# mLSTM head: value projections, scores and weighted-value sums interleaved across the tensor, scalar and vector engines

A Trainium2 kernel in raw Bass, reviewed for correctness before it was run.

## The reference

~~~python
import math
import jax, jax.numpy as jnp
from jax import lax
import numpy as np
D_MODEL = 2048
BATCH = 1
SEQ = 512
DEPTH = 1
CHUNK = 64
EPS = 1e-6
SSM_WIDTH = D_MODEL // 4
SSM_GROUP = 16
SSM_GROUPS = SSM_WIDTH // SSM_GROUP
SSM_STATE = 64
MLSTM_WIDTH = D_MODEL - SSM_WIDTH
MLSTM_HEADS = 4
MLSTM_HEAD_DIM = MLSTM_WIDTH // MLSTM_HEADS
CONV_WIDTH = 4
PEER_HEADS = 8
PEER_QUERY_DIM = 256
PEER_NKEYS = 128
PEER_TOPK = 16
PEER_EXPERTS = PEER_NKEYS * PEER_NKEYS
PEER_TOKEN_BLOCK = 128
IN_SPLITS = (SSM_WIDTH, MLSTM_WIDTH, MLSTM_WIDTH, MLSTM_HEADS, MLSTM_HEADS, D_MODEL, D_MODEL)
IN_WIDTH = sum(IN_SPLITS)
IN_OFFSETS = tuple(int(o) for o in np.cumsum(IN_SPLITS)[:-1])
kernel_name = 'hybrid_s5_mlstm_peer_block'
def rmsnorm(x, g):
    xf = x.astype(jnp.float32)
    y = xf * lax.rsqrt(jnp.mean(xf * xf, axis=-1, keepdims=True) + EPS)
    return (y * g.astype(jnp.float32)).astype(x.dtype)
def s5_branch(u, lam_re, lam_im, log_dt, b_re, b_im, c_re, c_im, d_skip, w_glu):
    bsz, seq, _ = u.shape
    f32 = jnp.float32
    uf = u.astype(f32).reshape(bsz, seq, SSM_GROUPS, SSM_GROUP)
    lam = lax.complex(lam_re.astype(f32), lam_im.astype(f32))
    dt = jnp.exp(log_dt.astype(f32))[:, None]
    a_bar = jnp.exp(lam * dt)
    b_bar = ((a_bar - 1.0) / lam)[..., None] * lax.complex(b_re.astype(f32), b_im.astype(f32))
    bu = jnp.einsum('gph,bsgh->bsgp', b_bar, uf.astype(jnp.complex64))
    a_full = jnp.broadcast_to(a_bar, bu.shape)
    def combine(left, right):
        a_l, b_l = left
        a_r, b_r = right
        return a_r * a_l, a_r * b_l + b_r
    _, states = lax.associative_scan(combine, (a_full, bu), axis=1)
    c = lax.complex(c_re.astype(f32), c_im.astype(f32))
    y = jnp.real(jnp.einsum('ghp,bsgp->bsgh', c, states)) + d_skip.astype(f32).reshape(SSM_GROUPS, SSM_GROUP) * uf
    y = jax.nn.gelu(y.reshape(bsz, seq, SSM_WIDTH)).astype(u.dtype)
    val, gate = jnp.split(y @ w_glu, 2, axis=-1)
    return val * jax.nn.sigmoid(gate)
def causal_conv(x, w, b):
    seq = x.shape[1]
    xp = jnp.pad(x, ((0, 0), (CONV_WIDTH - 1, 0), (0, 0)))
    out = b
    for j in range(CONV_WIDTH):
        out = out + xp[:, j:j + seq] * w[j]
    return out
def _to_chunks(t):
    b, s = t.shape[:2]
    t = t.reshape((b, s // CHUNK, CHUNK) + t.shape[2:])
    t = jnp.swapaxes(t, 2, 3)
    return jnp.moveaxis(t, 1, 0)
def mlstm_chunkwise(q, k, v, i_pre, logf):
    bsz, seq, nh, dk = q.shape
    dv = v.shape[-1]
    f32 = jnp.float32
    causal = jnp.tril(jnp.ones((CHUNK, CHUNK), dtype=bool))
    def step(carry, inp):
        c_prev, n_prev, m_prev = carry
        qc, kc, vc, ic, fc = inp
        bcum = jnp.cumsum(fc, axis=-1)
        log_w = bcum[..., :, None] - bcum[..., None, :] + ic[..., None, :]
        log_w = jnp.where(causal, log_w, -jnp.inf)
        log_inter = bcum + m_prev[..., None]
        m_t = jnp.maximum(log_inter, jnp.max(log_w, axis=-1))
        w = jnp.exp(log_w - m_t[..., None])
        inter = jnp.exp(log_inter - m_t)
        sw = jnp.einsum('bhtd,bhsd->bhts', qc, kc) * w
        num = jnp.einsum('bhts,bhse->bhte', sw, vc) + inter[..., None] * jnp.einsum('bhed,bhtd->bhte', c_prev, qc)
        den = jnp.sum(sw, axis=-1) + inter * jnp.einsum('bhd,bhtd->bht', n_prev, qc)
        h = num / jnp.maximum(jnp.abs(den), jnp.exp(-m_t))[..., None]
        b_last = bcum[..., -1]
        m_new = m_t[..., -1]
        w_end = jnp.exp(b_last[..., None] - bcum + ic - m_new[..., None])
        decay = jnp.exp(b_last + m_prev - m_new)
        c_new = decay[..., None, None] * c_prev + jnp.einsum('bhs,bhse,bhsd->bhed', w_end, vc, kc)
        n_new = decay[..., None] * n_prev + jnp.einsum('bhs,bhsd->bhd', w_end, kc)
        return (c_new, n_new, m_new), h
    init = (jnp.zeros((bsz, nh, dv, dk), f32), jnp.zeros((bsz, nh, dk), f32), jnp.zeros((bsz, nh), f32))
    xs = (_to_chunks(q), _to_chunks(k), _to_chunks(v), _to_chunks(i_pre), _to_chunks(logf))
    _, hs = lax.scan(step, init, xs)
    hs = jnp.swapaxes(jnp.moveaxis(hs, 0, 1), 2, 3)
    return hs.reshape(bsz, seq, nh, dv)
def mlstm_branch(xm, z, i_raw, f_raw, conv_w, conv_b, w_q, w_k, w_v, b_i, b_f, mh_gain, skip, w_proj):
    bsz, seq, _ = xm.shape
    f32 = jnp.float32
    heads = lambda t: t.reshape(bsz, seq, MLSTM_HEADS, MLSTM_HEAD_DIM)
    xc = jax.nn.silu(causal_conv(xm, conv_w, conv_b))
    q = jnp.einsum('bshd,hde->bshe', heads(xc), w_q).astype(f32)
    k = (jnp.einsum('bshd,hde->bshe', heads(xc), w_k) * MLSTM_HEAD_DIM ** -0.5).astype(f32)
    v = jnp.einsum('bshd,hde->bshe', heads(xm), w_v).astype(f32)
    i_pre = (i_raw + b_i).astype(f32)
    logf = jax.nn.log_sigmoid((f_raw + b_f).astype(f32))
    h = mlstm_chunkwise(q, k, v, i_pre, logf)
    h = jax.nn.sigmoid(heads(z).astype(f32)) * h
    mu = jnp.mean(h, axis=-1, keepdims=True)
    var = jnp.mean(jnp.square(h - mu), axis=-1, keepdims=True)
    h = ((h - mu) * lax.rsqrt(var + EPS)).reshape(bsz, seq, MLSTM_WIDTH)
    h = h * mh_gain.astype(f32) + skip.astype(f32) * xc.astype(f32)
    return h.astype(xm.dtype) @ w_proj
def peer(h, w_query, key1, key2, expert_u, expert_v):
    bsz, seq, d = h.shape
    n_tok = bsz * seq
    hk = PEER_HEADS * PEER_TOPK
    t = h.reshape(n_tok, d)
    qr = (t @ w_query).reshape(n_tok, PEER_HEADS, PEER_QUERY_DIM)
    q1, q2 = jnp.split(qr, 2, axis=-1)
    s1 = jnp.einsum('thd,hnd->thn', q1, key1).astype(jnp.float32)
    s2 = jnp.einsum('thd,hnd->thn', q2, key2).astype(jnp.float32)
    v1, i1 = lax.top_k(s1, PEER_TOPK)
    v2, i2 = lax.top_k(s2, PEER_TOPK)
    cand = (v1[..., :, None] + v2[..., None, :]).reshape(n_tok, PEER_HEADS, PEER_TOPK * PEER_TOPK)
    cand_idx = (i1[..., :, None] * PEER_NKEYS + i2[..., None, :]).reshape(n_tok, PEER_HEADS, PEER_TOPK * PEER_TOPK)
    top_s, pos = lax.top_k(cand, PEER_TOPK)
    experts = jnp.take_along_axis(cand_idx, pos, axis=-1)
    gates = jax.nn.softmax(top_s, axis=-1).astype(h.dtype)
    def block(args):
        tb, eb, gb = args
        u = jnp.take(expert_u, eb, axis=0)
        act = jax.nn.gelu(jnp.einsum('ted,td->te', u, tb)) * gb
        vv = jnp.take(expert_v, eb, axis=0)
        return jnp.einsum('te,ted->td', act, vv)
    nb = n_tok // PEER_TOKEN_BLOCK
    out = lax.map(block, (t.reshape(nb, PEER_TOKEN_BLOCK, d),
                          experts.reshape(nb, PEER_TOKEN_BLOCK, hk),
                          gates.reshape(nb, PEER_TOKEN_BLOCK, hk)))
    return out.reshape(bsz, seq, d)
def setup_inputs(seed: int = 0) -> dict:
    key = jax.random.key(seed)
    keys = jax.random.split(key, 40)
    cnt = [0]
    f32 = jnp.float32
    def nk():
        cnt[0] += 1
        return keys[cnt[0] - 1]
    def nrm(shape, scale):
        return jax.random.normal(nk(), shape, f32) * scale
    L = DEPTH
    G, P, H = SSM_GROUPS, SSM_STATE, SSM_GROUP
    hd = MLSTM_HEAD_DIM
    half = PEER_QUERY_DIM // 2
    return {
        'x': nrm((BATCH, SEQ, D_MODEL), 1.0),
        'norm1_g': 1.0 + nrm((L, D_MODEL), 0.02),
        'w_in': nrm((L, D_MODEL, IN_WIDTH), D_MODEL ** -0.5),
        'lam_re': -0.5 + nrm((L, G, P), 0.01),
        'lam_im': jnp.pi * jnp.arange(P, dtype=f32) + nrm((L, G, P), 0.01),
        'log_dt': jax.random.uniform(nk(), (L, G), f32, math.log(1e-3), math.log(1e-1)),
        'b_re': nrm((L, G, P, H), (2 * H) ** -0.5),
        'b_im': nrm((L, G, P, H), (2 * H) ** -0.5),
        'c_re': nrm((L, G, H, P), (2 * P) ** -0.5),
        'c_im': nrm((L, G, H, P), (2 * P) ** -0.5),
        'd_skip': nrm((L, SSM_WIDTH), 1.0),
        'w_glu': nrm((L, SSM_WIDTH, 2 * D_MODEL), SSM_WIDTH ** -0.5),
        'conv_w': nrm((L, CONV_WIDTH, MLSTM_WIDTH), 0.5),
        'conv_b': nrm((L, MLSTM_WIDTH), 0.02),
        'w_q': nrm((L, MLSTM_HEADS, hd, hd), hd ** -0.5),
        'w_k': nrm((L, MLSTM_HEADS, hd, hd), hd ** -0.5),
        'w_v': nrm((L, MLSTM_HEADS, hd, hd), hd ** -0.5),
        'b_i': nrm((L, MLSTM_HEADS), 0.1),
        'b_f': jnp.linspace(3.0, 6.0, MLSTM_HEADS, dtype=f32) + nrm((L, MLSTM_HEADS), 0.1),
        'mh_gain': 1.0 + nrm((L, MLSTM_WIDTH), 0.02),
        'mlstm_skip': 1.0 + nrm((L, MLSTM_WIDTH), 0.02),
        'w_mlstm_out': nrm((L, MLSTM_WIDTH, D_MODEL), MLSTM_WIDTH ** -0.5),
        'w_out': nrm((L, D_MODEL, D_MODEL), D_MODEL ** -0.5),
        'norm2_g': 1.0 + nrm((L, D_MODEL), 0.02),
        'w_query': nrm((L, D_MODEL, PEER_HEADS * PEER_QUERY_DIM), D_MODEL ** -0.5),
        'key1': nrm((L, PEER_HEADS, PEER_NKEYS, half), half ** -0.5),
        'key2': nrm((L, PEER_HEADS, PEER_NKEYS, half), half ** -0.5),
        'expert_u': nrm((L, PEER_EXPERTS, D_MODEL), D_MODEL ** -0.5),
        'expert_v': nrm((L, PEER_EXPERTS, D_MODEL), (PEER_HEADS * PEER_TOPK) ** -0.5),
        'norm_f_g': 1.0 + nrm((D_MODEL,), 0.02),
    }
def reference(x, norm1_g, w_in, lam_re, lam_im, log_dt, b_re, b_im, c_re, c_im, d_skip, w_glu,
              conv_w, conv_b, w_q, w_k, w_v, b_i, b_f, mh_gain, mlstm_skip, w_mlstm_out, w_out,
              norm2_g, w_query, key1, key2, expert_u, expert_v, norm_f_g):
    h = x
    for l in range(DEPTH):
        hn = rmsnorm(h, norm1_g[l])
        proj = hn @ w_in[l]
        u_ssm, xm, z, i_raw, f_raw, g_a, g_b = jnp.split(proj, IN_OFFSETS, axis=-1)
        y_a = s5_branch(u_ssm, lam_re[l], lam_im[l], log_dt[l], b_re[l], b_im[l],
                        c_re[l], c_im[l], d_skip[l], w_glu[l])
        y_b = mlstm_branch(xm, z, i_raw, f_raw, conv_w[l], conv_b[l], w_q[l], w_k[l], w_v[l],
                           b_i[l], b_f[l], mh_gain[l], mlstm_skip[l], w_mlstm_out[l])
        merged = jax.nn.sigmoid(g_a) * y_a + jax.nn.sigmoid(g_b) * y_b
        h = h + merged @ w_out[l]
        h = h + peer(rmsnorm(h, norm2_g[l]), w_query[l], key1[l], key2[l], expert_u[l], expert_v[l])
    return rmsnorm(h, norm_f_g)
_drawn_inputs = setup_inputs
def setup_inputs(seed=0):
    import zlib
    import numpy as np
    out = dict(_drawn_inputs(seed))
    spreads = {}
    factors = {'lam_re': 64.0,
     'lam_im': 40.656,
     'log_dt': 42.48,
     'b_re': 55.344,
     'b_im': 56.032,
     'c_re': 55.68,
     'c_im': 56.568,
     'conv_b': 3.374,
     'b_i': 200.0,
     'mh_gain': 17.695,
     'mlstm_skip': 31.009,
     'norm2_g': 26.517,
     'norm_f_g': 23.239}
    for name, (base, spread) in spreads.items():
        noise = np.random.default_rng([zlib.crc32(name.encode()), seed]).standard_normal(out[name].shape)
        drawn = base * np.exp(spread * noise) if base else spread * noise
        out[name] = __import__('jax').numpy.asarray(drawn.astype(out[name].dtype))
    for name, factor in factors.items():
        out[name] = (out[name] * factor).astype(out[name].dtype)
    return out
~~~

## The kernel before

This version passed the check below.

Parts that the change does not touch are left out, as marked.

~~~python
from contextlib import ExitStack
import numpy as np
import concourse.bass as bass
from concourse import mybir
ALU = mybir.AluOpType
ACT = mybir.ActivationFunctionType
AX_X = mybir.AxisListType.X
F32 = mybir.dt.float32
F32R = mybir.dt.float32r
I32 = mybir.dt.int32
U32 = mybir.dt.uint32
P = 128
T = 512
D = 2048
KC = D // P
SSM_W, ML_W, HEADS, HD = 512, 1536, 4, 384
SC, MC, HC = SSM_W // P, ML_W // P, HD // P
TB = T // P
STATE, GROUP, GROUPS = 64, 16, 32
PH, NKEY, TOPK = 8, 128, 16
EPS = 1e-6
UNIT = 2048
U_SSM, U_XM, U_Z, U_GA, U_GB = 0, 4, 16, 28, 44
U_GLU, U_QKV, U_YB, U_WO = 60, 68, 76, 92
U_HEAD = 108
U_FILL = U_HEAD + 6 * PH
U_HOT = U_FILL + 4
GROUPS_E = 32
TD = T - P
BLOCKS = TD // 32
N_UP = 4 * GROUPS_E
N_FILL, N_HOT = 4 * PH, 4 * PH + 4
N_PLAIN = N_HOT + 4 * BLOCKS
U_PLAIN = U_HOT + 4 * BLOCKS
U_DOWN = U_FILL + N_UP - N_FILL
EARLY = GROUPS_E
U_PAIR = U_DOWN + 4 * (EARLY - 1)
N_STREAM = U_PAIR + 8 * (GROUPS_E - EARLY) + 4
GROUPS_D = GROUPS_E // 2
SLOTS = PH * TOPK
BATCH = 9
O_GLU, O_QKV, O_YB, O_WO, O_UP = 60, 92, 132, 148, 164
V_G1, V_G2, V_GF, V_DSKIP, V_CW, V_CB, V_GAIN, V_SKIP = 0, 16, 32, 48, 52, 100, 112, 124
V_LRE, V_LIM, V_LDT, V_BI, V_BF, N_VEC = 136, 152, 168, 184, 185, 186
LOG2E, LN2_HI, LN2_LO = 1.4426950408889634, 0.693359375, -2.12194440e-4
ROUND = 12582912.0
HALF_PI = (1.5703125, 4.837512969970703125e-4, 7.54978995489188216e-8)
NEG_BIG = -3.0e38
S5_STEPS, ML_STEPS, PK_STEPS, PICK_STEPS = 180, 14, 67, 64
def build(nc, a, out_d):
    ctx = ExitStack()
    with ctx:
        base = (nc.sbuf_base + 63) // 64 * 64
        room = nc.sbuf_usable_end - base
        def S(name, shape, dt, kb):
            size = 4 * int(np.prod(shape[1:]))
            assert kb * 1024 + size <= room, (name, kb * 1024 + size, room)
            return nc.alloc_sbuf_tensor_at(name, shape, dt, offset=base + int(kb * 1024))
        def sem(name):
            return ctx.enter_context(nc.semaphore(name))
# ... lines 61 to 112 left out
        k_lo = S("k_lo", [P, HC, T], F32R, 114)
        v_hi = S("v_hi", [P, TB, HD], F32R, 120)
        v_lo = S("v_lo", [P, TB, HD], F32R, 126)
        p_hi = S("p_hi", [P, TB, T], F32R, 132)
        p_lo = S("p_lo", [P, TB, T], F32R, 140)
        m_bc = S("m_bc", [P, T], F32, 148)
        em_bc = S("em_bc", [P, T], F32, 150)
# ... lines 120 to 179 left out
        def bank(name):
            return ctx.enter_context(nc.psum_tensor(name, [P, T], F32))
# ... lines 182 to 184 left out
        pv = [bank("pv0"), bank("pv1")]
        heads_out = [pv[0], pv[1], st]
        qkv_bank = [mm[0], mm[1], sb_[0], sb_[1], mm[0], mm[1], mm[0], mm[1], mm[0], mm[1]]
        bank_parts = [b[:].rearrange("p (t a j) -> p t a j", t=2, a=2) for b in (pv[0], pv[1], sb_[0], sb_[1])]
# ... lines 189 to 192 left out
        spill = nc.dram_tensor("spill", (56, P, T), F32).ap()
        xc_d = nc.dram_tensor("xc_d", (MC, 2, P, T), F32R).ap()
        ya_d = nc.dram_tensor("ya_d", (KC, P, T), F32).ap()
        ev_d = nc.dram_tensor("ev_d", (NKEY * NKEY, D), F32).ap()
        gates_d = nc.dram_tensor("gates_d", (3, HEADS, T), F32).ap()
        h2_d = nc.dram_tensor("h2_d", (P, KC, T), F32).ap()
        up_d = nc.dram_tensor("up_d", (N_UP, P, T), F32).ap()
        g_d = nc.dram_tensor("g_d", (BLOCKS, P, P, 32), F32).ap()
# ... lines 201 to 219 left out
        xc_out, xc_in = [sem("xc_out0"), sem("xc_out1")], [sem("xc_in0"), sem("xc_in1")]
        xmhi_done, xmlo_done = sem("xmhi_done"), sem("xmlo_done")
        qkv_hi_done = sem("qkv_hi_done")
        s_done, en_done, ex_done = sem("s_done"), sem("en_done"), sem("ex_done")
        pf_done, phi_done, plo_done = sem("pf_done"), sem("phi_done"), sem("plo_done")
        den_done, pv_done, pv_free, hz_done = sem("den_done"), sem("pv_done"), sem("pv_free"), sem("hz_done")
        mu_done, hc_done, hsq_done, var_done = sem("mu_done"), sem("hc_done"), sem("hsq_done"), sem("var_done")
        vln_done, std_done, xs_done, hf_done, hfhi_done, hflo_done = sem("vln_done"), sem("std_done"), sem("xs_done"), sem("hf_done"), sem("hfhi_done"), sem("hflo_done")
        yl_in = [sem("yl_in0"), sem("yl_in1")]
# ... lines 229 to 290 left out
        def _(pool):
# ... lines 292 to 344 left out
            xc_src = xc_d.rearrange("c r p t -> r p c t")
            for g, cs in enumerate((slice(0, HC), slice(HC, MC))):
                for r, dst in enumerate((xc_hi, xc_lo)):
                    pool.wait_ge(proj_done, O_GLU)
                    pool.dma_start(dst[:, cs, :], xc_src[r, :, cs, :]).then_inc(xc_in[g], 16)
            def glu_block(p, b):
                pool.wait_ge(proj_free, O_GLU + 4 * p + 2 * b + 2)
# ... lines 352 to 363 left out
            def z_gate(h):
                pool.wait_ge(sz_in, 16 * h + 16)
                for c in range(HC):
                    pool.wait_ge(pv_free, 3 * h + c + 1)
                    pool.tensor_tensor(hh[:, c, :], hh[:, c, :], sz[:, c, :], ALU.mult).then_inc(hz_done, 1)
            def skips(h, blocks):
                for c in blocks:
                    pool.wait_ge(hf_done, 3 * h + c - 1 if c >= 2 else 3 * h)
                    pool.tensor_tensor(xcf[:, c % 2, :], xc_hi[:, 3 * h + c, :].bitcast(F32),
                                       xc_lo[:, 3 * h + c, :].bitcast(F32), ALU.add).then_inc(xs_done, 1)
            def xm_low(h):
                for c in range(HC):
                    pool.wait_ge(xmhi_done, 3 * h + c + 1)
                    pool.tensor_tensor(xm_lo[:, c, :], xmr[:, c, :], xm_hi[:, c, :].bitcast(F32), ALU.subtract)\
                        .then_inc(xmlo_done, 1)
            def next_xm(h):
                pool.wait_ge(xmlo_done, 3 * h + 3)
                pool.dma_start(xmr[:], xm_heads[h + 1]).then_inc(xm_in, 16)
            def head(h, first, last, before_last):
                if not first:
                    z_gate(h - 1)
                pool.wait_ge(en_done, 4 * h)
                pool.wait_ge(pv_free, 3 * h)
                pool.dma_start(m_bc[:], gates_d[1, h].partition_broadcast(P)).then_inc(bcst_in, 16)
                pool.dma_start(em_bc[:], gates_d[2, h].partition_broadcast(P)).then_inc(bcst_in, 16)
                with nc.allow_non_contiguous_dma(reason="one value a partition"):
                    pool.dma_start(gcol[:], gates_d[0, h].rearrange("(s p) -> p s", p=P)).then_inc(bcst_in, 16)
                pool.wait_ge(hz_done, 3 * h)
# ... lines 392 to 424 left out
            def add_square(r, d, buf, b):
                pool.wait_ge(qsum_done, (KC + 1) * r + d + 1)
                pool.wait_ge(sq_done, KC * (r + 1) + d + 1)
                pool.tensor_tensor(sq_sum[:], sq_sum[:], buf[:, b, :], ALU.add).then_inc(qsum_done, 1)
            pool.wait_ge(pv_free, MC)
            pool.memset(sq_sum[:], 0.0).then_inc(qsum_done, 1)
            with pool.Fori(0, KC // 2 - 1) as p:
# ... lines 432 to 509 left out
        def _(act):
# ... lines 511 to 598 left out
                act.activation(y_hi[:, c, :], dtmp[:, 0, :], ACT.Copy).then_inc(yhi_done, 1)
            act.wait_ge(bc_in, 16 * (SC + 1))
            act.wait_ge(cm_done, 16)
            act.wait_ge(ylo_done, SC)
            split_hi(U_GLU // 2, 1, (proj_done, O_GLU))
            with act.Fori(0, 4) as q:
                for k in range(2):
                    for b in range(2):
                        act.wait_ge(proj_done, O_GLU + 8 * q + 4 * k + 2 * b + 2)
                        act.wait_ge(proj_free, O_GLU + 8 * q + 4 * k + 2 * b - 2)
                        act.activation(sgt[:, b, :], (mm, pv)[b][1][:], ACT.Sigmoid).then_inc(sg_done, 1)
                    split_hi(U_GLU // 2 + q + 1, k, (proj_done, O_GLU + 8 * q + 4 * k + 4))
            def xm_high(h):
                act.wait_ge(xm_in, 16 * h + 16)
                for c in range(HC):
                    act.activation(xm_hi[:, c, :], xmr[:, c, :], ACT.Copy).then_inc(xmhi_done, 1)
            def tail_squares(h):
                for c in range(HC):
                    act.wait_ge(hc_done, 3 * h + c + 1)
                    act.activation(hsq[c], hh[:, c, :], ACT.Square).then_inc(hsq_done, 1)
            def tail_root(h):
                act.wait_ge(msd_done, h + 1)
                act.activation(rs[:], rd[:], ACT.Ln).then_inc(vln_done, 1)
                act.wait_ge(vln_done, h + 1)
                act.activation(rs[:], rs[:], ACT.Exp, scale=-0.5).then_inc(std_done, 1)
            def tail_high(h):
                for c in range(HC):
                    met()
                    act.wait_ge(hf_done, 3 * h + c + 1)
                    act.activation(xc_hi[:, 3 * h + c, :], hh[:, c, :], ACT.Copy).then_inc(hfhi_done, 1)
            def head(h, first, last):
                def qkv(j):
                    act.wait_ge(proj_done, O_QKV + 10 * h + j + 1)
                    src, scale = qkv_bank[j][:], HD ** -0.5 if 3 <= j < 6 else 1.0
                    dst = q_hi[:, j, :] if j < 3 else k_hi[:, j - 3, :] if j < 6 else v_hi[:, j - 6, :]
                    act.activation(dst, src if j < 6 else src[:, 0:HD], ACT.Copy, scale=scale).then_inc(qkv_hi_done, 1)
                def weights(s):
                    act.wait_ge(en_done, 4 * h + s + 1)
                    act.activation(ex[:, s % 2, 0:T - P * s], ex[:, s % 2, 0:T - P * s], ACT.Exp).then_inc(ex_done, 1)
                def weighted_high(s):
                    act.wait_ge(pf_done, 4 * h + s + 1)
                    act.activation(p_hi[:, s, P * s:T], pf[:, s % 2, 0:T - P * s], ACT.Copy).then_inc(phi_done, 1)
                qkv(0)
                qkv(1)
                qkv(2)
                if not first:
                    tail_squares(h - 1)
                qkv(3)
                qkv(4)
                qkv(5)
                if not first:
                    tail_root(h - 1)
                weights(0)
                weights(1)
                weighted_high(0)
                qkv(6)
                weighted_high(1)
                qkv(7)
                weights(2)
                weights(3)
                qkv(8)
                qkv(9)
                split_hi(U_QKV // 2 + h + 1, 0, (proj_done, O_QKV + 10 * h + 10))
                weighted_high(2)
                weighted_high(3)
                split_hi(U_QKV // 2 + h + 1, 1)
                if not last:
                    xm_high(h + 1)
                if not first:
                    tail_high(h - 1)
            act.wait_ge(proj_done, O_QKV)
            xm_high(0)
            head(0, True, False)
            with act.Fori(1, HEADS - 1) as h:
                head(h, False, False)
            head(HEADS - 1, False, True)
            tail_squares(HEADS - 1)
            tail_root(HEADS - 1)
            tail_high(HEADS - 1)
            def merged_high(p, k, split=True):
                if split:
                    next_hi(U_YB // 2 + p, k, (proj_done, O_YB + 2 * p + k))
                met()
                act.wait_ge(mt_done, 2 * p + k + 1)
                act.activation(mg_hi[:, 2 * p + k, :], mt[:, k, :], ACT.Copy).then_inc(mghi_done, 1)
            merged_high(0, 0, split=False)
            merged_high(0, 1)
            with act.Fori(1, KC // 2) as p:
                for k in range(2):
                    merged_high(p, k)
            act.wait_ge(key_in, 16)
            act.wait_ge(mglo_done, KC)
            act.activation(key_hi[:], key_raw[:], ACT.Copy).then_inc(khi_done, 1)
            with act.Fori(0, KC // 2) as p:
                for k in range(2):
                    next_hi(U_WO // 2 + p, k, (proj_done, O_WO + 2 * p + k))
                    act.wait_ge(qsum_done, 2 * p + k)
                    act.wait_ge(proj_free, O_WO + 2 * p + k + 1)
                    act.activation(sq[:, k, :], h2[:, 2 * p + k, :], ACT.Square).then_inc(sq_done, 1)
            g2 = vec[:, V_G2:V_G2 + KC]
            act.wait_ge(proj_done, O_UP)
            for d in range(KC):
                act.wait_ge(proj_free, O_WO + d + 1)
                act.activation(t_hi[:, d, :], h2[:, d, :], ACT.Copy, scale=g2[:, d:d + 1]).then_inc(ahi_done, 1)
                if d == 7:
                    next_hi(U_HEAD // 2, 0, (proj_done, O_UP))
            root(1)
            def norm_high(d):
                met()
                act.wait_ge(xn_done, KC + d + 1)
                if d < KC - 1:
                    act.wait_ge(qc_done, d + 1)
                else:
                    act.wait_ge(qp_done, 2)
                act.activation(t_hi[:, d, :], xt[:, d % 2, :], ACT.Copy).then_inc(ahi_done, 1)
            def first_query(k):
                act.wait_ge(qs_done, k + 1)
                act.activation(qq_hi[:, k, :], tq[:, k, :], ACT.Copy).then_inc(qhi_done, 1)
# ... lines 717 to 828 left out
        def _(dve):
# ... lines 830 to 834 left out
            def stepper(s, at):
                k = [0]
                def one(ins, wait=True, apart=False):
# ... lines 838 to 841 left out
                    if apart:
                        carrier()
                return one, k
            def carrier():
                dve.sem_inc(waited, 1)
# ... lines 847 to 864 left out
            def cols(v0, nv):
                return vec[:, v0:v0 + nv].rearrange("p (d o) -> p d o", o=1)
            dve.wait_ge(vec_in, 16)
            norm_scale(0)
# ... lines 869 to 885 left out
            C = {}
            def col(name):
                if name not in C:
                    C[name] = len(C)
                return cw[:, C[name], :]
            def ts(o, i, s1, s2, o1, o2=None):
                step(dve.tensor_scalar(o, i, s1, s2, o1, o2) if o2 is not None else
# ... lines 893 to 1101 left out
            def centre(h):
                dve.wait_ge(mu_done, h + 1)
                for c in range(HC):
                    dve.scalar_tensor_tensor(hh[:, c, :], st[:], -1.0 / HD, hh[:, c, :], ALU.mult, ALU.add)\
                        .then_inc(hc_done, 1)
            def variance(h):
                dve.wait_ge(var_done, h + 1)
# ... lines 1109 to 1112 left out
            def finish(one, h):
                for c in range(HC):
                    one(dve.scalar_tensor_tensor(hh[:, c, :], hh[:, c, :], cols(V_GAIN, MC)[:, 3 * h + c, :], rs[:],
                                                 ALU.mult, ALU.mult), wait=c == HC - 1)
                for c in range(HC):
                    dve.wait_ge(xs_done, 3 * h + c + 1)
                    dve.scalar_tensor_tensor(hh[:, c, :], xcf[:, c % 2, :], cols(V_SKIP, MC)[:, 3 * h + c, :],
                                             hh[:, c, :], ALU.mult, ALU.add).then_inc(hf_done, 1)
                for c in range(HC):
                    dve.wait_ge(hfhi_done, 3 * h + c + 1)
                    dve.tensor_tensor(xc_lo[:, 3 * h + c, :], hh[:, c, :], xc_hi[:, 3 * h + c, :].bitcast(F32),
                                      ALU.subtract).then_inc(hflo_done, 1)
            def head(one, h, first, last):
                def qkv(j):
                    dve.wait_ge(qkv_hi_done, 10 * h + j + 1)
                    src = qkv_bank[j]
                    if j < 3:
                        ins = dve.tensor_tensor(q_lo[:, j, :], src[:], q_hi[:, j, :].bitcast(F32), ALU.subtract)
                    elif j < 6:
                        ins = dve.scalar_tensor_tensor(k_lo[:, j - 3, :], src[:], HD ** -0.5,
                                                       k_hi[:, j - 3, :].bitcast(F32), ALU.mult, ALU.subtract)
                    else:
                        ins = dve.tensor_tensor(v_lo[:, j - 6, :], src[:, 0:HD], v_hi[:, j - 6, :].bitcast(F32),
                                                ALU.subtract)
                    ins.then_inc(proj_free, 1)
                def exponent(s):
                    dve.tensor_scalar(ex[:, s % 2, 0:T - P * s], m_bc[:, P * s:T], gcol[:, s:s + 1], 0.0,
                                      ALU.add, ALU.min).then_inc(en_done, 1)
                def weighted(s):
                    w = T - P * s
                    dve.wait_ge(ex_done, 4 * h + s + 1)
                    one(dve.tensor_tensor(ex[:, s % 2, 0:P], ex[:, s % 2, 0:P], tri[:], ALU.mult))
                    dve.wait_ge(s_done, 4 * h + s + 1)
                    dve.tensor_tensor(pf[:, s % 2, 0:w], sb_[s % 2][:, 0:w], ex[:, s % 2, 0:w], ALU.mult)\
                        .then_inc(pf_done, 1)
                def weighted_low(s):
                    dve.wait_ge(phi_done, 4 * h + s + 1)
                    dve.tensor_tensor(p_lo[:, s, P * s:T], pf[:, s % 2, 0:T - P * s],
                                      p_hi[:, s, P * s:T].bitcast(F32), ALU.subtract).then_inc(plo_done, 1)
                qkv(0)
                qkv(1)
                qkv(2)
                if not first:
                    centre(h - 1)
                qkv(3)
                qkv(4)
                if not first:
                    variance(h - 1)
                qkv(5)
                dve.wait_ge(bcst_in, 48 * h + 48)
                exponent(0)
                exponent(1)
                if not first:
                    scale(one, h - 1, last)
                weighted(0)
                weighted(1)
                weighted_low(0)
                qkv(6)
                exponent(2)
                weighted_low(1)
                qkv(7)
                exponent(3)
                qkv(8)
                qkv(9)
                weighted(2)
                weighted(3)
                weighted_low(2)
                weighted_low(3)
                split_lo(U_QKV // 2 + h + 1, 0)
                if not first:
                    finish(one, h - 1)
                split_lo(U_QKV // 2 + h + 1, 1)
                dve.wait_ge(den_done, h + 1)
                one(dve.scalar_tensor_tensor(rd[:], dn[:], -1.0, em_bc[:], ALU.mult, ALU.max))
                one(dve.tensor_tensor(rd[:], dn[:], rd[:], ALU.max))
                one(dve.reciprocal(rd[:], rd[:]))
                dve.wait_ge(hflo_done, 3 * h)
                for c in range(HC):
                    dve.wait_ge(pv_done, 3 * h + c + 1)
                    dve.tensor_tensor(hh[:, c, :], heads_out[c][:], rd[:], ALU.mult).then_inc(pv_free, 1)
            for b in range(2):
                dve.wait_ge(ya_out[b], 16 * 8)
            one, count = stepper(ml_step, 3 * MC)
            head(one, 0, True, False)
            steps0 = count[0]
            with dve.Fori(1, HEADS - 1) as h:
                one, count = stepper(ml_step, 3 * MC + steps0 + ML_STEPS * (h - 1))
                head(one, h, False, False)
                assert count[0] == ML_STEPS, count
            one, count = stepper(ml_step, 3 * MC + steps0 + ML_STEPS * (HEADS - 2))
            head(one, HEADS - 1, False, True)
            centre(HEADS - 1)
            variance(HEADS - 1)
            scale(one, HEADS - 1, True)
            finish(one, HEADS - 1)
            def merge(p, k, split=True):
                if split:
                    next_lo(U_YB // 2 + p, k)
                dve.wait_ge(yl_in[k], 32 * p + 32)
                dve.wait_ge(proj_done, O_YB + 2 * p + k + 1)
                dve.tensor_tensor(mt[:, k, :], mm[k][:], sbl[:, k, :], ALU.mult).then_inc(proj_free, 1)
                dve.wait_ge(proj_free, O_YB + 2 * p + k + 1)
                dve.tensor_tensor(mt[:, k, :], mt[:, k, :], yal[:, k, :], ALU.add).then_inc(mt_done, 1)
                dve.wait_ge(mghi_done, 2 * p + k + 1)
                dve.tensor_tensor(mg_lo[:, 2 * p + k, :], mt[:, k, :], mg_hi[:, 2 * p + k, :].bitcast(F32),
                                  ALU.subtract).then_inc(mglo_done, 1)
            merge(0, 0, split=False)
            merge(0, 1)
            with dve.Fori(1, KC // 2) as p:
                for k in range(2):
                    merge(p, k)
            with dve.Fori(0, KC // 2) as p:
                for k in range(2):
                    next_lo(U_WO // 2 + p, k)
                    dve.wait_ge(xr_in[k], 16 * p + 16)
                    dve.wait_ge(proj_done, O_WO + 2 * p + k + 1)
                    dve.tensor_tensor(h2[:, 2 * p + k, :], mm[k][:], xres[:, k, :], ALU.add).then_inc(proj_free, 1)
            for d in range(KC):
                dve.wait_ge(ahi_done, KC + d + 1)
                dve.scalar_tensor_tensor(t_lo[:, d, :], h2[:, d, :], vec[:, V_G2 + d:V_G2 + d + 1],
                                         t_hi[:, d, :].bitcast(F32), ALU.mult, ALU.subtract).then_inc(alo_done[d % 2], 1)
# ... lines 1234 to 1459 left out
        def _(pe):
            def mm3(out, lh, ll, rh, rl, start, stop):
                pe.matmul(out, lh, rh, start=start, stop=False)
                pe.matmul(out, lh, rl, start=False, stop=False)
                return pe.matmul(out, ll, rh, start=False, stop=stop)
            def w(k, c0, width=P):
                return whi[:, k, c0:c0 + width], wlo[:, k, c0:c0 + width]
            def proj(m, k, o, rh, rl, kc=KC, b=None, c0=0, wait=True):
                if wait:
# ... lines 1469 to 1471 left out
                for d in range(kc):
                    last = mm3(out, *w(k, c0 + P * d), rh[:, d, :], rl[:, d, :], d == 0, d == kc - 1)
                last.then_inc(proj_done, 1)
            def sum_squares(r):
# ... lines 1476 to 1482 left out
            for d in range(KC):
                pe.wait_ge(alo_done[d % 2], d // 2 + 1)
                last = mm3(mm[0][:], *w(0, P * d), hn_hi[:, d, :], hn_lo[:, d, :], d == 0, d == KC - 1)
            last.then_inc(proj_done, 1)
            pe.wait_ge(lo_done, 2)
            for d in range(KC):
                last = mm3(mm[1][:], *w(1, P * d), hn_hi[:, d, :], hn_lo[:, d, :], d == 0, d == KC - 1)
            last.then_inc(proj_done, 1)
            for nu in (2, 3):
# ... lines 1492 to 1505 left out
            with pe.Fori(0, SC) as c:
                for k in range(4):
# ... lines 1508 to 1511 left out
                    else:
                        pe.wait_ge(chunk_done, c + 1)
                        pe.wait_ge(bc_in, 16 * c + 16)
                        pe.wait_ge(ylo_done, c)
                    rows = slice(32 * k, 32 * k + 32)
                    pe.wait_ge(bus_done, 8 * c + 2 * k)
                    for r in range(2):
                        pe.matmul(sb_[r][:], bc[rows, r, :], uc[rows, :], start=True, stop=True).then_inc(bu_done, 1)
                    proj(m, 1, 2 * m + 1, hn_hi, hn_lo)
                s5_out(c, 3)
            pe.wait_ge(ylo_done, SC)
            pe.wait_ge(proj_free, O_GLU)
            with pe.Fori(0, 4) as q:
                for k in range(2):
                    pe.wait_ge(lo_done, U_GLU + 2 * q + k + 1)
                    for j in range(4):
                        pe.wait_ge(proj_free, O_GLU + 8 * q + 4 * k + 2 * (j // 2) - 2)
                        for d in range(SC):
                            last = mm3((mm, pv)[j // 2][j % 2][:], *w(k, 512 * j + P * d), y_hi[:, d, :], y_lo[:, d, :],
                                       d == 0, d == SC - 1)
                        last.then_inc(proj_done, 1)
            def mean(h):
                pe.wait_ge(pv_free, 3 * h + 3)
                for c in range(HC):
                    pe.wait_ge(hz_done, 3 * h + c + 1)
                    last = pe.matmul(st[:], ones[:], hh[:, c, :], start=(c == 0), stop=(c == HC - 1))
                last.then_inc(mu_done, 1)
            def squares(h):
                for c in range(HC):
                    pe.wait_ge(hsq_done, 3 * h + c + 1)
                    last = pe.matmul(dn[:], ones[:], hsq[c], start=(c == 0), stop=(c == HC - 1))
                last.then_inc(var_done, 1)
            def head(h, first):
                ma = U_QKV // 2 + h
                o = O_QKV + 10 * h
                def qk(j):
                    if j < 2:
                        pe.wait_ge(proj_free, o + j - 1)
                    elif j < 4:
                        pe.wait_ge(pf_done, 4 * h)
                    else:
                        pe.wait_ge(proj_free, o + j - 3)
                    for d in range(HC):
                        last = mm3(qkv_bank[j][:], *w(j // 3, HD * d + P * (j % 3)), xc_hi[:, 3 * h + d, :],
                                   xc_lo[:, 3 * h + d, :], d == 0, d == HC - 1)
                    last.then_inc(proj_done, 1)
                def value(s):
                    pe.wait_ge(proj_free, o + 6 + s - 1)
                    for d in range(HC):
                        vh, vl = w(0, 3 * HD, HD) if d == 0 else w(1, (2 + d) * HD, HD)
                        ts_ = slice(P * s, P * s + P)
                        last = mm3(mm[s % 2][:, 0:HD], xm_hi[:, d, ts_], xm_lo[:, d, ts_], vh, vl, d == 0, d == HC - 1)
                    last.then_inc(proj_done, 1)
                def scores(s):
                    pe.wait_ge(pf_done, 4 * h + s - 1 if s >= 2 else 4 * h)
                    ks = slice(P * s, P * s + P)
                    for d in range(HC):
                        last = mm3(sb_[s % 2][:, 0:T - P * s], k_hi[:, d, ks], k_lo[:, d, ks],
                                   q_hi[:, d, P * s:T], q_lo[:, d, P * s:T], d == 0, d == HC - 1)
                    last.then_inc(s_done, 1)
                def den(s):
                    pe.wait_ge(plo_done, 4 * h + s + 1)
                    pe.matmul(dn[:, P * s:T], ones_r[:], p_hi[:, s, P * s:T], start=(s == 0), stop=False)
                    return pe.matmul(dn[:, P * s:T], ones_r[:], p_lo[:, s, P * s:T], start=False, stop=(s == TB - 1))
                pe.wait_ge(lo_done, 2 * ma + 1)
                for j in range(3):
                    qk(j)
                if not first:
                    mean(h - 1)
                pe.wait_ge(lo_done, 2 * ma + 2)
                qk(3)
                qk(4)
                if not first:
                    squares(h - 1)
                qk(5)
                pe.wait_ge(proj_free, o + 6)
                scores(0)
                scores(1)
                pe.wait_ge(xmlo_done, 3 * h + 3)
                value(0)
                value(1)
                scores(2)
                value(2)
                scores(3)
                value(3)
                pe.wait_ge(msd_done, h)
                for s in range(TB):
                    last = den(s)
                last.then_inc(den_done, 1)
                pe.wait_ge(proj_free, o + 10)
                pe.wait_ge(pv_free, 3 * h)
                pe.wait_ge(hc_done, 3 * h)
                for c in range(HC):
                    cs = slice(P * c, P * c + P)
                    for s in range(TB):
                        last = mm3(heads_out[c][:, P * s:T], v_hi[:, s, cs], v_lo[:, s, cs],
                                   p_hi[:, s, P * s:T], p_lo[:, s, P * s:T], s == 0, s == TB - 1)
                    last.then_inc(pv_done, 1)
            pe.wait_ge(onesr_done, 1)
            pe.wait_ge(xc_in[0], 32)
            head(0, True)
            pe.wait_ge(xc_in[1], 32)
            with pe.Fori(1, HEADS) as h:
                head(h, False)
            def merged(k, chunks):
                for d in chunks:
                    last = mm3(mm[k][:], *w(k, P * d), xc_hi[:, d, :], xc_lo[:, d, :], d == 0, d == MC - 1)
                return last
            pe.wait_ge(lo_done, U_YB + 1)
            pe.wait_ge(hflo_done, MC - HC)
            merged(0, range(MC - HC))
            mean(HEADS - 1)
            pe.wait_ge(lo_done, U_YB + 2)
            merged(1, range(MC - HC))
            squares(HEADS - 1)
            pe.wait_ge(hflo_done, MC)
            for k in range(2):
                merged(k, range(MC - HC, MC)).then_inc(proj_done, 1)
            with pe.Fori(1, KC // 2) as p:
                for k in range(2):
                    proj(U_YB // 2 + p, k, O_YB + 2 * p + k, xc_hi, xc_lo, MC)
            pe.wait_ge(mglo_done, KC)
            with pe.Fori(0, KC // 2) as p:
                for k in range(2):
                    proj(U_WO // 2 + p, k, O_WO + 2 * p + k, mg_hi, mg_lo)
            def query(hd, k, first=False):
                pe.wait_ge(lo_done, U_HEAD + 6 * hd + k + 1)
                if not first:
                    pe.wait_ge(qlo_done, 2 * hd)
                for d in range(KC):
                    if first and k == 0:
                        pe.wait_ge(alo_done[d % 2], KC // 2 + d // 2 + 1)
                    last = mm3(pv[k][:], *w(k, P * d), t_hi[:, d, :], t_lo[:, d, :], d == 0, d == KC - 1)
                    if first and k == 1 and d < KC - 1:
                        last.then_inc(qc_done, 1)
                last.then_inc(qp_done, 1)
            def key_scores(hd):
                for k in range(2):
                    pe.wait_ge(qlo_done, 2 * hd + k + 1)
                    pe.wait_ge(sco_free, 2 * hd)
                    for tb in range(TB):
                        ts_ = slice(P * tb, P * tb + P)
                        last = mm3(sb_[k][:, ts_], qq_hi[:, k, ts_], qq_lo[:, k, ts_],
                                   key_hi[:, hd, k, :], key_lo[:, hd, k, :], True, True)
                    last.then_inc(sco_done, 1)
            def head_up(hd, jj):
                proj(U_HEAD // 2 + 3 * hd + 1 + jj // 2, jj % 2, O_UP + 4 * hd + jj, t_hi, t_lo)
            query(0, 0, first=True)
            sum_squares(1)
            query(0, 1, first=True)
            pe.wait_ge(lo_done, U_HEAD + 3)
            pe.wait_ge(proj_free, O_UP - 1)
            for d in range(KC):
                pe.wait_ge(alo_done[d % 2], KC + d // 2 + 1)
                last = mm3(mm[0][:], *w(0, P * d), t_hi[:, d, :], t_lo[:, d, :], d == 0, d == KC - 1)
            last.then_inc(proj_done, 1)
            head_up(0, 1)
# ... lines 1669 to 1690 left out
            with pe.Fori(0, BLOCKS) as r:
                for s in range(4):
# ... lines 1693 to 1695 left out
                    for d in range(KC):
                        last = mm3(mm[k][:], *w(k, P * d), t_hi[:, d, :], t_lo[:, d, :], d == 0, d == KC - 1)
                        if d == 7:
                            pe.wait_ge(hot_done, n + 1)
# ... lines 1700 to 1710 left out
            def down(g, v):
# ... lines 1712 to 1715 left out
                for b in range(4):
                    if h == 0:
                        pe.wait_ge(v_free, 16 * g + 4 * q + b + 1)
                    for jj in range(4):
                        last = mm3(vo2[q % 2][b][:, 0:TD], *w(k, 512 * jj + P * b), actb[:, (g + 1) % 2, 0, 4 * h + jj, :],
                                   actb[:, (g + 1) % 2, 1, 4 * h + jj, :], h == 0 and jj == 0, h == 1 and jj == 3)
                    if h == 1:
# ... lines 1723 to 1746 left out
def _blocks(w):
    din, f = w.shape
    return w.reshape(din // P, P, f // P, P).transpose(2, 1, 0, 3).reshape(f // P, P, din)
def _stream(i):
    s = np.zeros((N_STREAM, P, UNIT), np.float32)
# ... lines 1752 to 1774 left out
    s[N_STREAM - 4:] = down[-4:]
    return s
def _vectors(i):
    v = np.zeros((P, N_VEC), np.float32)
# ... lines 1779 to 1793 left out
    v[32:32 + HEADS, V_BF] = i["b_f"][0]
    return v
def _s5_tables(i):
    b_tab = np.zeros((SC + 1, P, 2, P), np.float32)
    c_tab = np.zeros((P, 2, 16, 32), np.float32)
    for g in range(GROUPS):
        c, k, half = g // 8, g // 2 % 4, g % 2
        ch, st = 32 * k + GROUP * half, STATE * half
        for r, (b, cm) in enumerate((("b_re", "c_re"), ("b_im", "c_im"))):
            b_tab[c, ch:ch + GROUP, r, st:st + STATE] = i[b][0, g].T
            c_tab[st:st + STATE, r, g // 2, GROUP * half:GROUP * half + GROUP] = i[cm][0, g].T
    return b_tab, c_tab
def kernel(**inputs):
    import concourse.bacc as _bacc
# ... lines 1808 to 1822 left out
    args = {n: nc.dram_tensor(n, v.shape, F32, kind="ExternalInput").ap() for n, v in arrays.items()}
    out = nc.dram_tensor("out", (P, KC, T), F32, kind="ExternalOutput").ap()
    build(nc, args, out)
    r = _run(nc, [arrays], core_ids=[0])
    y = r.results[0]["out"]
    return np.ascontiguousarray(y.transpose(2, 1, 0)).reshape(1, T, D)
~~~

## The change

The change shortens the critical path of each mLSTM head. It alternates value projections with score blocks on TensorE and starts the weighted-value sums for the first two key blocks before the last two are ready. ScalarE and VectorE are reordered to follow the same block-by-block pipeline, so the exponent, weighting and high/low splits of one block overlap the matmuls of the next. The arithmetic, the semaphores and their counts are meant to stay as they were.

~~~diff
--- before.py
+++ after.py
@@ -649,18 +649,18 @@
                 if not first:
                     tail_root(h - 1)
                 weights(0)
                 weights(1)
+                qkv(6)
                 weighted_high(0)
-                qkv(6)
-                weighted_high(1)
                 qkv(7)
                 weights(2)
+                weighted_high(1)
+                qkv(8)
                 weights(3)
-                qkv(8)
+                weighted_high(2)
                 qkv(9)
                 split_hi(U_QKV // 2 + h + 1, 0, (proj_done, O_QKV + 10 * h + 10))
-                weighted_high(2)
                 weighted_high(3)
                 split_hi(U_QKV // 2 + h + 1, 1)
                 if not last:
                     xm_high(h + 1)
@@ -1163,21 +1163,21 @@
                 exponent(0)
                 exponent(1)
                 if not first:
                     scale(one, h - 1, last)
+                qkv(6)
                 weighted(0)
+                exponent(2)
+                weighted_low(0)
+                qkv(7)
                 weighted(1)
-                weighted_low(0)
-                qkv(6)
-                exponent(2)
+                exponent(3)
                 weighted_low(1)
-                qkv(7)
-                exponent(3)
                 qkv(8)
+                weighted(2)
+                weighted_low(2)
                 qkv(9)
-                weighted(2)
                 weighted(3)
-                weighted_low(2)
                 weighted_low(3)
                 split_lo(U_QKV // 2 + h + 1, 0)
                 if not first:
                     finish(one, h - 1)
@@ -1568,8 +1568,14 @@
                     for d in range(HC):
                         last = mm3(sb_[s % 2][:, 0:T - P * s], k_hi[:, d, ks], k_lo[:, d, ks],
                                    q_hi[:, d, P * s:T], q_lo[:, d, P * s:T], d == 0, d == HC - 1)
                     last.then_inc(s_done, 1)
+                def weighted_values(c, blocks):
+                    cs = slice(P * c, P * c + P)
+                    for s in blocks:
+                        last = mm3(heads_out[c][:, P * s:T], v_hi[:, s, cs], v_lo[:, s, cs],
+                                   p_hi[:, s, P * s:T], p_lo[:, s, P * s:T], s == 0, s == TB - 1)
+                    return last
                 def den(s):
                     pe.wait_ge(plo_done, 4 * h + s + 1)
                     pe.matmul(dn[:, P * s:T], ones_r[:], p_hi[:, s, P * s:T], start=(s == 0), stop=False)
                     return pe.matmul(dn[:, P * s:T], ones_r[:], p_lo[:, s, P * s:T], start=False, stop=(s == TB - 1))
@@ -1583,31 +1589,28 @@
                 qk(4)
                 if not first:
                     squares(h - 1)
                 qk(5)
+                pe.wait_ge(xmlo_done, 3 * h + 3)
+                value(0)
                 pe.wait_ge(proj_free, o + 6)
                 scores(0)
-                scores(1)
-                pe.wait_ge(xmlo_done, 3 * h + 3)
-                value(0)
-                value(1)
-                scores(2)
-                value(2)
-                scores(3)
-                value(3)
+                for s in (1, 2, 3):
+                    value(s)
+                    scores(s)
+                pe.wait_ge(plo_done, 4 * h + 2)
+                pe.wait_ge(proj_free, o + 8)
+                pe.wait_ge(pv_free, 3 * h)
+                pe.wait_ge(hc_done, 3 * h)
+                for c in range(HC):
+                    weighted_values(c, (0, 1))
                 pe.wait_ge(msd_done, h)
                 for s in range(TB):
                     last = den(s)
                 last.then_inc(den_done, 1)
                 pe.wait_ge(proj_free, o + 10)
-                pe.wait_ge(pv_free, 3 * h)
-                pe.wait_ge(hc_done, 3 * h)
                 for c in range(HC):
-                    cs = slice(P * c, P * c + P)
-                    for s in range(TB):
-                        last = mm3(heads_out[c][:, P * s:T], v_hi[:, s, cs], v_lo[:, s, cs],
-                                   p_hi[:, s, P * s:T], p_lo[:, s, P * s:T], s == 0, s == TB - 1)
-                    last.then_inc(pv_done, 1)
+                    weighted_values(c, (2, 3)).then_inc(pv_done, 1)
             pe.wait_ge(onesr_done, 1)
             pe.wait_ge(xc_in[0], 32)
             head(0, True)
             pe.wait_ge(xc_in[1], 32)
~~~

## The check

The check is the build for the chip, then a run in the instruction-level simulator with its race detector on. The run must end, and the outputs must be finite and agree with the reference within bounds. The ways it can end:

A. it passes
B. a data race: two accesses to the same memory (SBUF, PSUM or DRAM) that nothing orders, a PSUM bank conflict among them
C. a semaphore race: a wait that different increments can meet, or an increment or clear that is not ordered with a wait and can change what the wait sees
D. deadlock or hang: instructions wait on each other for ever, whether the build finds the cycle, the simulator stops, or the run times out
E. NaN or inf turns up in an output or on the way
F. wrong values: finite, but they differ from the reference by more than the check allows
G. a read of memory that was never written or still holds another tile's data, or an access out of bounds
H. the build refuses the kernel: no space, an operand or instruction that the hardware rules do not allow, or a check of the builder such as low-precision accumulation
I. the chip stops the program with an error

## The review, before the run

Notation: `o = O_QKV + 10h`. `mm`, `sb_`, `pv`, `st` and `dn` are separate PSUM banks.

**Deadlock, walked across the three engines**
- PE runs `value(0)` (needs `proj_free` o+5), `scores(0)` (o+6), `value(1)` (o+6), `scores(1)`, `value(2)` (o+7), `scores(2)` (`pf_done` 4h+1), `value(3)` (o+8), `scores(3)` (`pf_done` 4h+2).
- DVE `qkv(6)` needs ACT `qkv(6)`, which needs `proj_done` o+7 from `value(0)` and follows `weights(0)` and `weights(1)`. Both exponents were already issued.
- DVE `weighted(0)` needs `scores(0)`. `weighted_low(0)` needs ACT `weighted_high(0)`, which comes directly after `qkv(6)`.
- ACT `weights(2)` needs `exponent(2)`, and `weights(3)` needs `exponent(3)`. Each is issued on DVE before the `phi_done` wait that would depend on it.
- DVE `qkv(8)` needs `value(2)`, which needs only `qkv(6)`. `qkv(9)` needs `value(3)`, which needs only `qkv(7)`. No cycle.
- `value(0)` now waits for `xmlo_done` 3h+3 before any score. `xm_low(h)` waits on `xmhi_done`, produced by ACT at the end of the previous head. The omitted Pool lines would have to wait on this head's scores first to close a cycle, and nothing visible does.

**PSUM banks**
- `value(s)` reuses `mm[s % 2]`. The count o+6+s-1 is exactly DVE's read of the previous occupant (`qkv(4)`, `qkv(5)`, `qkv(6)`, `qkv(7)`). ACT's read comes earlier through `qkv_hi_done`.
- `sb_` is freed by o+6, then by `pf_done` 4h+1 and 4h+2.
- The early sums write `pv[0]`, `pv[1]` and `st`. `pv_free` 3h and `hc_done` 3h moved up with them, so the previous head's output reads and `centre` are finished.
- Each of these banks sees one `start` at `s == 0` over all 512 columns. `den` runs in between but starts only `dn`. The PSUM page of the Trainium skill says `first_mm` clears only its own bank, so the open partial sums survive. `merged` around `mean` already used this pattern.

**Operands of the split sum**
- Blocks 0 and 1: `pe.wait_ge(plo_done, 4 * h + 2)` covers both parts of p, since DVE waited on `phi_done`. `pe.wait_ge(proj_free, o + 8)` covers v blocks 0 and 1.
- Blocks 2 and 3: `den` waits up to `plo_done` 4h+4, and `proj_free` o+10 is kept.
- `pv_done` still increments three times a head, after the last block.

**Reuse of weights and p/v tiles**
- `split_hi` still waits for `proj_done` o+10, the increment of `value(3)`, the last reader of `whi`/`wlo`.
- `p_hi`, `p_lo`, `v_hi` and `v_lo` of the next head are written after DVE's `pv_done` wait or behind later PE increments.
- `pf` slot 0 is rewritten by `weighted(2)` after `phi_done` 4h+1 and after the `one(...)` wait, which follows `weighted_low(0)`.

**Counts**
- In a head, every semaphore keeps one producer engine and its order 0, 1, 2, …

**Least trusted place**
- `exponent(2)` now directly follows `weighted(0)`. The latter's last instruction reads `ex[:, 0]` and `exponent(2)` overwrites it, with no semaphore between. `exponent(3)` after `weighted(1)` does the same on slot 1.
- Before the change, the `phi_done` waits in `weighted_low` stood between them.
- This is a write after a read on one in-order engine. The VectorE page of the Trainium skill measures stale data only for read-after-write, and says the next op does not start until the pipe empties. The code's own-engine waits mostly guard read-after-write.
- `dve.wait_ge(hflo_done, 3 * h)` looks like a guard for a same-engine write after read. A detector that demands a semaphore there would report this pair.
- ACT's in-place exponentials on `ex` are ordered by `ex_done` and `en_done`.

**Numerics**: each bank still sums s = 0…3 in the same order, so values are unchanged.

Chances: A 0.63, B 0.24, C 0.02, D 0.05, E 0.01, F 0.02, G 0.01, H 0.02, I 0.00.

Forecast: A

## The result

The version failed with a data race.

~~~text
RaceCondition: Single-core race (core 0)
WRITE(ex_115) without proper synchronization with prior op READ(ex_115) which is DVE instruction #1163, but this WRITE is only synchronized with DVE instructions through #1162.
Prior Instruction I-6019 : DVE TensorTensor wait:S[s_done]>=1 out=[dt.float32@pf_112_set:[[1024, 128], [1, 512]]] in=[dt.float32@sc0_set:[[512, 128], [1, 512]], dt.float32@ex_115_set:[[1024, 128], [1, 512]]] op=AluOpType.mult  update:S[pf_done]++1
Current Instruction I-6020 : DVE TensorScalarPtr out=[dt.float32@ex_115_set:[[1024, 128], [1, 256]]] in=[dt.float32@m_bc_106_set+256:[[512, 128], [1, 256]], dt.float32@gcol_118_set+2:[[4, 128], [1, 1]], 0] op0=AluOpType.add reverse0=False op1=AluOpType.min reverse1=False apply_transpose=False is_tensor_scalar_addr=False is_scalar_tensor_tensor=False is_tensor_tensor_scan=False negate_second_output=False  update:S[en_done]++1
~~~

## The repair

A later version passed the same check. Against the failing version:

~~~diff
--- before.py
+++ after.py
@@ -1130,18 +1130,20 @@
                         ins = dve.tensor_tensor(q_lo[:, j, :], src[:], q_hi[:, j, :].bitcast(F32), ALU.subtract)
                     elif j < 6:
                         ins = dve.scalar_tensor_tensor(k_lo[:, j - 3, :], src[:], HD ** -0.5,
                                                        k_hi[:, j - 3, :].bitcast(F32), ALU.mult, ALU.subtract)
                     else:
                         ins = dve.tensor_tensor(v_lo[:, j - 6, :], src[:, 0:HD], v_hi[:, j - 6, :].bitcast(F32),
                                                 ALU.subtract)
                     ins.then_inc(proj_free, 1)
                 def exponent(s):
+                    if s >= 2:
+                        dve.wait_ge(pf_done, 4 * h + s - 1)
                     dve.tensor_scalar(ex[:, s % 2, 0:T - P * s], m_bc[:, P * s:T], gcol[:, s:s + 1], 0.0,
                                       ALU.add, ALU.min).then_inc(en_done, 1)
                 def weighted(s):
                     w = T - P * s
                     dve.wait_ge(ex_done, 4 * h + s + 1)
                     one(dve.tensor_tensor(ex[:, s % 2, 0:P], ex[:, s % 2, 0:P], tri[:], ALU.mult))
                     dve.wait_ge(s_done, 4 * h + s + 1)
                     dve.tensor_tensor(pf[:, s % 2, 0:w], sb_[s % 2][:, 0:w], ex[:, s % 2, 0:w], ALU.mult)\
                         .then_inc(pf_done, 1)
~~~

## Why

The two instructions can be read off the message. The current one, I-6020, writes 256 columns of `ex`, reads `m_bc` at +256 and `gcol` at +2, and increments `en_done`. With `T = 512` and `P = 128` that is `exponent(2)`: `T - P * 2 = 256`, and the slot is `2 % 2 = 0`.

The prior one, I-6019, multiplies all 512 columns of `sc0` by `ex` into `pf`, waits for `s_done` at 1 and increments `pf_done`. That is the second instruction of `weighted(0)`. Its wait is `4 * h + s + 1`, so the value 1 places it in head 0, the unrolled first call.

Both run on VectorE and both use slot 0 of `ex`. The multiply reads it and the exponent overwrites its first 256 columns.

In the passing version the order was `weighted(0)`, `weighted(1)`, `weighted_low(0)`, `qkv(6)`, `exponent(2)`. `weighted_low(0)` waits for `phi_done` at 4h+1. ScalarE raises that in `weighted_high(0)`, after its own wait for `pf_done` at 4h+1, which the multiply itself raises. So a chain through ScalarE proved the read complete before slot 0 was rewritten. No line says that this was the wait's job.

The change issues `weighted(0)`, `exponent(2)`, `weighted_low(0)`. The rewrite now comes directly after the read and ahead of the waits that used to cover it. The last wait VectorE has met inside `weighted(0)` is for `s_done`, which TensorE raises and which says nothing about the multiply's own completion. Hence the message: the write is synchronized with VectorE instructions through #1162, while the read is #1163. #1162 is probably the triangular multiply issued through `one(...)`, but the stepper's lines are left out.

`exponent(3)` after `weighted(1)` has the same shape on slot 1. The output shown holds one report, so that pair was not shown failing.

The repair adds two lines to `exponent`: `if s >= 2:` and `dve.wait_ge(pf_done, 4 * h + s - 1)`.
- For s = 2 it waits for 4h+1, which `weighted(0)` raises.
- For s = 3 it waits for 4h+2, which `weighted(1)` raises.
- `pf_done` rises four times a head, so the 4h base holds on each trip.
- The awaited increment always comes from an earlier VectorE instruction, so the wait adds no cycle.

This is real ordering through a completion increment, so it cures the missing edge instead of hiding it. The check passed with only these lines added.

The reordered ScalarE sequence, the TensorE interleaving, `weighted_values` and the moved `pv_free` and `hc_done` waits have nothing to do with the report. They stay in the later version that passed.

The evidence does not settle whether a chip would ever show wrong data for this pair.

## On a chip

Not shown: the page "VectorE: DVE Perf Modes" measures stale data only for a same-engine read after a write. It says that the next op does not start until the pipe is empty, but it also says that an op that is not held starts earlier, so it does not prove this write after read safe. If the overwrite did overtake the read, `pf` would take in raw exponents and the values would be wrong.

## The review in hindsight

The review named the cause and chose another letter. Its "Least trusted place" has the exact pair: "`exponent(2)` now directly follows `weighted(0)`. The latter's last instruction reads `ex[:, 0]` and `exponent(2)` overwrites it, with no semaphore between." It also saw that the `phi_done` waits used to stand there.

The step that went wrong was to excuse it: "This is a write after a read on one in-order engine." The forecast then assumed that the detector takes issue order on one engine as completion order for a write after a read, although the review added that a detector that demands a semaphore would report the pair. It leaned on the pipe-drain sentence and left out that the same page calls the drain no visibility fence and says that an op not held starts earlier.

The code held the counter-evidence, and the review quoted it. `dve.wait_ge(hflo_done, 3 * h)` waits on increments from VectorE's own subtracts, which read `hh`, just before VectorE writes `hh`. Together with the lost `phi_done` wait, that made B the stronger forecast. The check asks for an ordering, and the review had already established that no line supplied one.

The rest held: the deadlock walk, the PSUM banks and the split sum were untouched by the repair, and the repaired version passed.

## What to carry to other kernels

When instructions on one engine are reordered, list for each slot that is used again the last reader and the wait that proves this reader complete, reads by the same engine included. A wait written for another purpose may be the only thing covering the reuse, and moving the overwrite ahead of it removes the cover with no line deleted. Here the race detector did not accept issue order on VectorE as an ordering for a write after a read. A wait on the reader's own completion semaphore just before the overwrite satisfied it.
